# A change to a kernel

A Trainium2 kernel in Tile. Each change is traced through the code before it is run; then its result is given, and at the end why.

## The inputs

From the reference program:

~~~python
D_MODEL = 1024
BATCH = 1
SEQ = 1024
DEPTH = 1
CHUNK = 64
EPS = 1e-6
D_MIX = D_MODEL
D_A = D_MIX // 2
A_HEADS = 4
A_HEAD_DIM = D_A // A_HEADS
GMLP_BLOCK = 128
D_B = D_MIX - D_A
B_HEADS = 4
B_KEY_DIM = D_B // B_HEADS
B_VAL_DIM = D_B // B_HEADS
D_BK = B_HEADS * B_KEY_DIM
D_BV = B_HEADS * B_VAL_DIM
D_IN = 2 * D_A + 2 * D_BK + 2 * D_BV
N_GROUPS = 4
EXPERTS_PER_GROUP = 8
N_EXPERTS = N_GROUPS * EXPERTS_PER_GROUP
TOP_K_IN_GROUP = 2
D_EXPERT = D_MODEL // 2
MOE_BLOCK = 256
kernel_name = "hybrid_gmlp_hgrn2_hiermoe_block"
_drawn_inputs = setup_inputs
def setup_inputs(seed: int = 0) -> dict:
    key = jax.random.key(seed)
    ks = jax.random.split(key, 20)
    nrm = jax.random.normal
    f32 = jnp.float32
    d = D_MODEL
    return {
        "x": nrm(ks[0], (BATCH, SEQ, d), f32),
        "norm1_gain": 1.0 + 0.05 * nrm(ks[1], (DEPTH, d), f32),
        "w_in": nrm(ks[2], (DEPTH, d, D_IN), f32) * d ** -0.5,
        "gmlp_v_gain": 1.0 + 0.05 * nrm(ks[3], (DEPTH, D_A), f32),
        "gmlp_w_s": nrm(ks[4], (DEPTH, A_HEADS, GMLP_BLOCK, GMLP_BLOCK), f32) * 0.5 * GMLP_BLOCK ** -0.5,
        "gmlp_b_s": 1.0 + 0.1 * nrm(ks[5], (DEPTH, A_HEADS, GMLP_BLOCK), f32),
        "hgrn_lower_bounds": 0.1 * nrm(ks[6], (DEPTH + 1, D_BK), f32),
        "hgrn_out_gain": 1.0 + 0.05 * nrm(ks[7], (DEPTH, D_BV), f32),
        "w_out": nrm(ks[8], (DEPTH, D_MIX, d), f32) * D_MIX ** -0.5,
        "norm2_gain": 1.0 + 0.05 * nrm(ks[9], (DEPTH, d), f32),
        "w_group_router": nrm(ks[10], (DEPTH, d, N_GROUPS), f32) * d ** -0.5,
        "b_group_router": 0.01 * nrm(ks[11], (DEPTH, N_GROUPS), f32),
        "w_expert_router": nrm(ks[12], (DEPTH, d, N_EXPERTS), f32) * d ** -0.5,
        "b_expert_router": 0.01 * nrm(ks[13], (DEPTH, N_EXPERTS), f32),
        "w_gate": nrm(ks[14], (DEPTH, N_EXPERTS, d, D_EXPERT), f32) * d ** -0.5,
        "w_up": nrm(ks[15], (DEPTH, N_EXPERTS, d, D_EXPERT), f32) * d ** -0.5,
        "w_down": nrm(ks[16], (DEPTH, N_EXPERTS, D_EXPERT, d), f32) * D_EXPERT ** -0.5,
        "final_gain": 1.0 + 0.05 * nrm(ks[17], (d,), f32),
    }
def setup_inputs(seed=0):
    import zlib
    import numpy as np
    out = dict(_drawn_inputs(seed))
    spreads = {}
    factors = {'gmlp_v_gain': 3.264,
     'hgrn_lower_bounds': 4.891,
     'b_group_router': 8.0,
     'b_expert_router': 3.679}
    for name, (base, spread) in spreads.items():
        noise = np.random.default_rng([zlib.crc32(name.encode()), seed]).standard_normal(out[name].shape)
        drawn = base * np.exp(spread * noise) if base else spread * noise
        out[name] = __import__('jax').numpy.asarray(drawn.astype(out[name].dtype))
    for name, factor in factors.items():
        out[name] = (out[name] * factor).astype(out[name].dtype)
    return out
~~~

## The kernel

This version passes the check below. Parts that the changes do not touch are left out, as marked.

~~~python
from contextlib import ExitStack
import concourse.bass as bass
import concourse.tile as tile
from concourse import mybir
from concourse.bass import ds
from concourse._compat import with_exitstack
F32 = mybir.dt.float32
F32R = mybir.dt.float32r
BF16 = mybir.dt.bfloat16
I32 = mybir.dt.int32
AF = mybir.ActivationFunctionType
OP = mybir.AluOpType
AX = mybir.AxisListType
PSUM = bass.MemoryType.PSUM
DRAM = bass.MemoryType.DRAM
P = 128
S = 1024
D = 1024
KT = D // P
NT = S // P
DIN = 3072
CH = 64
H = 4
NE = 32
# ... lines 25 to 34 stand in the diff
@with_exitstack
def body(ctx, tc, x, norm1_gain, w_in, v_gain, w_s, b_s, lower, out_gain, w_out, norm2_gain,
         w_gr, b_gr, w_er, b_er, w_gate, w_up, w_down, final_gain, out):
    nc = tc.nc
    V, A, T, G = nc.vector, nc.scalar, nc.tensor, nc.gpsimd
    x2, out2 = x[0], out[0]
    w_in2, w_out2 = w_in[0], w_out[0]
    wg3, wu3, wd3 = w_gate[0], w_up[0], w_down[0]
    def bc(src, n):
        return bass.AP(tensor=src.tensor, offset=src.offset, ap=[[0, P], [1, n]])
# ... lines 45 to 51 stand in the diff
    ident = const([P, P], F32, "ident")
    V.memset(ident, 1.0)
    G.affine_select(ident, ident, pattern=[[1, P]], compare_op=OP.is_equal, fill=0.0, base=0, channel_multiplier=-1)
    upto = const([P, P], I32, "upto")
    V.memset(upto, 1)
    G.affine_select(upto, upto, pattern=[[1, P]], compare_op=OP.is_ge, fill=0, base=0, channel_multiplier=-1)
    before_f = const([P, P], F32, "before_f")
    V.memset(before_f, 1.0)
    G.affine_select(before_f, before_f, pattern=[[1, P]], compare_op=OP.is_gt, fill=0.0, base=0, channel_multiplier=-1)
    before = const([P, P], BF16, "before")
    V.tensor_copy(before, before_f)
    ones = const([P, P], BF16, "ones")
    V.memset(ones, 1.0)
    ones_f = const([P, 1], F32, "ones_f")
    V.memset(ones_f, 1.0)
    eps = const([P, 1], F32, "eps")
    V.memset(eps, EPS)
    down8 = const([P, EPG], F32, "down8")
    G.iota(down8, pattern=[[-1, EPG]], base=EPG, channel_multiplier=0, allow_small_or_imprecise_dtypes=True)
    base_row = const([P, NE], F32, "base_row")
    G.iota(base_row, pattern=[[CAP, NE]], base=0, channel_multiplier=0, allow_small_or_imprecise_dtypes=True)
    vg = const([P, 512], F32, "vg")
    nc.scalar.dma_start(vg, bc(v_gain, 512))
    og = const([P, 512], F32, "og")
    nc.scalar.dma_start(og, bc(out_gain, 512))
    bs = const([P, H, P], F32, "bs")
    nc.scalar.dma_start(bs.rearrange("p a b -> p (a b)"), bc(b_s, 512))
    wr = const([P, KT, NG + NE], F32, "wr")
    nc.scalar.dma_start(wr[:, :, 0:NG], w_gr[0].rearrange("(k p) c -> p k c", p=P))
    nc.scalar.dma_start(wr[:, :, NG:], w_er[0].rearrange("(k p) c -> p k c", p=P))
    rb = const([P, NG + NE], F32, "rb")
    nc.scalar.dma_start(rb[:, 0:NG], bc(b_gr, NG))
# ... lines 84 to 90 stand in the diff
    def bank(tag, bufs=1, dt=F32):
        return ps.tile([P, 512], dt, name=tag, tag=tag, bufs=bufs)
    wstack = ExitStack()
    wpool = wstack.enter_context(tc.tile_pool(name="wpool", bufs=9, side="left"))
    mixh = wstack.enter_context(tc.tile_pool(name="mixh", bufs=1, side="left"))
    mhi, mlo = {}, {}
    def mix_tiles(pool, k):
        mhi[k] = pool.tile([P, S], F32R, name=f"mhi{k}")
        mlo[k] = pool.tile([P, S], F32R, name=f"mlo{k}")
    for h in range(H):
        mix_tiles(mixh, 4 + h)
    n1stack = ExitStack()
    n1pool = n1stack.enter_context(tc.tile_pool(name="n1pool", bufs=1, side="right"))
    nh = n1pool.tile([P, KT, S], F32R, name="nh")
    nl = n1pool.tile([P, KT, S], F32R, name="nl")
    hst = ExitStack()
    hp = hst.enter_context(tc.tile_pool(name="hp", bufs=1, side="left"))
    g1 = hp.tile([P, D], F32, name="g1", tag="b")
    nc.scalar.dma_start(g1, bc(norm1_gain, D))
# ... lines 110 to 122 stand in the diff
    def head_src(h):
        def f(k):
            return bass.AP(tensor=w_in2.tensor, offset=w_in2.offset + k * P * DIN + 1024 + h * P,
                           ap=[[DIN, P], [512, 4], [1, P]])
        return f
    def pair_src(p):
        def f(k):
            return bass.AP(tensor=w_in2.tensor, offset=w_in2.offset + k * P * DIN + p * 256,
                           ap=[[DIN, P], [512, 2], [1, 256]])
        return f
    def rstd(ss, n, pool, name, w):
        r = pool.tile([P, w], F32, name=name)
        A.activation(r, ss, AF.Sqrt, bias=eps, scale=1.0 / n)
        V.reciprocal(r, r)
        return r
    chunk = load_chunk(head_src(0))
    for t in range(NT):
        xt = hp.tile([P, D], F32, name="xt", tag=("qe", "ke")[t % 2])
        nc.sync.dma_start(xt, rows(x2, t * P, P))
        sq = hp.tile([P, D], F32, name="n1", tag=("ki", "q")[t % 2])
        ss = hp.tile([P, 1], F32, name="ss", bufs=2)
        A.activation(sq, xt, AF.Square, accum_out=ss)
        r = rstd(ss, D, hp, "rs", 1)
        V.scalar_tensor_tensor(sq, xt, r, g1, op0=OP.mult, op1=OP.mult)
        for half in range(2):
            pt = bank("tp", 2).rearrange("p (a b) -> p a b", a=4)
            for k in range(4):
                T.transpose(pt[:, k, :], sq[:, (4 * half + k) * P:(4 * half + k + 1) * P], ident)
            hi = nh[:, 4 * half:4 * half + 4, t * P:(t + 1) * P]
            split(hi, nl[:, 4 * half:4 * half + 4, t * P:(t + 1) * P], pt)
    def mm3(acc, k, n, lh, ll, rh, rl):
        T.matmul(acc, lh, rh, start=k == 0, stop=False)
        T.matmul(acc, lh, rl, start=False, stop=False)
        T.matmul(acc, ll, rh, start=False, stop=k == n - 1)
    def proj_t(chunk, c0, half):
        acc = bank("acc", 3)
        for k in range(KT):
            hi, lo = chunk[k]
            ts = slice(512 * half, 512 * half + 512)
            mm3(acc, k, KT, hi[:, c0:c0 + P], lo[:, c0:c0 + P], nh[:, k, ts], nl[:, k, ts])
        return acc
    def proj_n(chunk, t):
        acc = bank("acc", 3)[:, :256]
        for k in range(KT):
            hi, lo = chunk[k]
# ... lines 168 to 179 stand in the diff
        V.tensor_tensor(lt[:, i], lt[:, i], lm, op=OP.subtract)
    A.activation(lt, lt, AF.Exp)
    V.tensor_tensor(lm, lt[:, 0], lt[:, 1], op=OP.add)
    V.reciprocal(lm, lm)
    lb = hp.tile([P, H], F32, name="lb")
    V.tensor_tensor(lb, lt[:, 0], lm, op=OP.mult)
    lb1 = hp.tile([P, H], F32, name="lb1")
    V.tensor_scalar(lb1, lb, -1.0, 1.0, op0=OP.mult, op1=OP.add)
    wst = const([P, H, P], F32, "wst")
    ws_n = hp.tile([P, H, P], F32, name="ws_n", tag="sq", bufs=2)
    nc.scalar.dma_start(ws_n, w_s[0].rearrange("g i j -> i g j"))
    wsp = bank("tp", 2).rearrange("p (a b) -> p a b", a=H)
    for g in range(H):
        T.transpose(wsp[:, g, :], ws_n[:, g, :], ident)
# ... lines 194 to 197 left out
    for i in range(2):
        s_t = hp.tile([P, 4, P], F32, name=f"sc{i}")
        V.memset(s_t, 0.0)
        sc.append(s_t)
    def head(h, chunk, nxt, natural_first):
        nat = hp.tile([P, NT, 2, P], F32, name="nat")
        def naturals():
            for t in range(NT):
                acc = proj_n(chunk, t)
                A.copy(nat[:, t], acc)
        if natural_first:
            naturals()
        kk = hp.tile([P, S], F32, name="kk")
        q = hp.tile([P, S], F32, name="q")
        for half in range(2):
            acc = proj_t(chunk, P, half)
            A.activation(kk[:, 512 * half:512 * half + 512], acc, AF.Sigmoid)
        for half in range(2):
            acc = proj_t(chunk, 0, half)
            qs = q[:, 512 * half:512 * half + 512]
            A.activation(qs, acc, AF.Sigmoid)
            V.tensor_tensor(qs, acc, qs, op=OP.mult)
# ... lines 220 to 222 left out
        b = hp.tile([P, S], F32, name="b")
        V.tensor_scalar(kk, kk, lb1[:, h:h + 1], lb[:, h:h + 1], op0=OP.mult, op1=OP.add)
        A.activation(b, kk, AF.Ln)
        V.tensor_scalar(kk, kk, -1.0, 1.0, op0=OP.mult, op1=OP.add)
        b8 = b.rearrange("p (c j) -> p c j", j=8)
        for j in range(1, 8):
            V.tensor_tensor(b8[:, :, j], b8[:, :, j], b8[:, :, j - 1], op=OP.add)
        tot = hp.tile([P, S // 8], F32, name="tot")
        V.tensor_copy(tot, b8[:, :, 7])
        t8 = tot.rearrange("p (c j) -> p c j", j=8)
        for j in range(1, 8):
            V.tensor_tensor(t8[:, :, j], t8[:, :, j], t8[:, :, j - 1], op=OP.add)
        b64 = b.rearrange("p (c j i) -> p c j i", j=8, i=8)
        V.tensor_tensor(b64[:, :, 1:], b64[:, :, 1:], t8[:, :, 0:7, None].to_broadcast([P, S // CH, 7, 8]), op=OP.add)
        bc64 = b.rearrange("p (c i) -> p c i", i=CH)
        b2 = b.rearrange("p (t c i) -> p t c i", c=2, i=CH)
        k2 = kk.rearrange("p (t c i) -> p t c i", c=2, i=CH)
        q2 = q.rearrange("p (t c i) -> p t c i", c=2, i=CH)
        ke = hp.tile([P, S], F32, name="ke")
        V.tensor_tensor(ke.rearrange("p (c i) -> p c i", i=CH), bc64,
                        bc64[:, :, CH // 2 - 1:CH // 2].to_broadcast([P, S // CH, CH]), op=OP.subtract)
        qe = hp.tile([P, S], F32, name="qe")
        A.activation(qe, ke, AF.Exp)
        V.tensor_tensor(qe, q, qe, op=OP.mult)
        A.activation(ke, ke, AF.Exp, scale=-1.0)
        V.tensor_tensor(ke, kk, ke, op=OP.mult)
        qo = hp.tile([P, NT, CH], F32, name="qo")
        A.activation(qo, b2[:, :, 1], AF.Exp)
        V.tensor_tensor(qo, qo, q2[:, :, 1], op=OP.mult)
        ko = hp.tile([P, NT, CH], F32, name="ko")
        V.tensor_tensor(ko, b2[:, :, 0, CH - 1:CH].to_broadcast([P, NT, CH]), b2[:, :, 0], op=OP.subtract)
        A.activation(ko, ko, AF.Exp)
        V.tensor_tensor(ko, ko, k2[:, :, 0], op=OP.mult)
# ... lines 256 to 261 left out
        V.tensor_tensor(ki, kk, ki, op=OP.mult)
# ... lines 263 to 265 left out
        V.tensor_tensor(b, q, b, op=OP.mult)
# ... lines 267 to 271 left out
        for half in range(2):
            kn = hp.tile([P, 4, P], F32, name="kn", bufs=2)
            pt = bank("tp", 2).rearrange("p (a b) -> p a b", a=4)
# ... lines 275 to 285 left out
            sm = sc[half]
            V.copy_predicated(sm, upto[:, None, :].to_broadcast([P, 4, P]), sp)
            up = bank("up").rearrange("p (a b) -> p a b", a=4)
            op = bank("op").rearrange("p (a b) -> p a b", a=4)
            for i in range(4):
                t = 4 * half + i
                vt = nat[:, t, 0]
                T.matmul(op[:, i], sm[:, i], vt, start=True, stop=state is None)
                if state is not None:
                    T.matmul(op[:, i], bt[:, t], state, start=False, stop=True)
                if t == NT - 1:
                    break
                T.matmul(up[:, i], kn[:, i], vt, start=True, stop=True)
                new = hp.tile([P, P], F32, name="state", bufs=2)
                if state is None:
                    V.tensor_copy(new, up[:, i])
                else:
                    V.scalar_tensor_tensor(new, state, dec[:, t:t + 1], up[:, i], op0=OP.mult, op1=OP.add)
                state = new
            sq = hp.tile([P, 4, P], F32, name="sq", bufs=2)
            A.activation(sq, op, AF.Square)
            ss = hp.tile([P, 4], F32, name="ss4", bufs=2)
            V.tensor_reduce(ss, sq, axis=AX.X, op=OP.add)
            r = rstd(ss, P, hp, "rs4", 4)
            for i in range(4):
                V.scalar_tensor_tensor(sq[:, i], op[:, i], r[:, i:i + 1], gs[:, 4 * half + i], op0=OP.mult, op1=OP.mult)
            pt = bank("tp", 2).rearrange("p (a b) -> p a b", a=4)
            for i in range(4):
                T.transpose(pt[:, i, :], sq[:, i], ident)
            hs = slice(512 * half, 512 * half + 512)
            split(mhi[4 + h][:, hs], mlo[4 + h][:, hs], pt.rearrange("p a b -> p (a b)"))
        return following
    for h in range(H):
        nsrc = head_src(h + 1) if h + 1 < H else pair_src(0)
        chunk = head(h, chunk, lambda: load_chunk(nsrc), h == 0)
    hst.close()
    mixg = wstack.enter_context(tc.tile_pool(name="mixg", bufs=1, side="left"))
    for g in range(H):
        mix_tiles(mixg, g)
    gst = ExitStack()
    gp = gst.enter_context(tc.tile_pool(name="gp", bufs=1, side="left"))
    def wout_src(c):
        def f(k):
            return w_out2[k * P:(k + 1) * P, c * 512:(c + 1) * 512]
        return f
    for p in range(2):
        gv = gp.tile([P, NT, 2, P], F32, name="gv")
        ss = gp.tile([P, NT * 2], F32, name="ssv")
        for t in range(NT):
            acc = proj_n(chunk, t)
            A.activation(gv[:, t], acc, AF.Gelu)
            for g in range(2):
                s_ = gp.tile([P, P], F32, name="scr", bufs=2)
                V.scalar_tensor_tensor(s_, gv[:, t, g], 1.0, gv[:, t, g], op0=OP.mult, op1=OP.mult,
                                       accum_out=ss[:, 2 * t + g:2 * t + g + 1])
        r = rstd(ss, P, gp, "rsv", NT * 2)
        for t in range(NT):
            for g in range(2):
                cc = (2 * p + g) * P
                V.scalar_tensor_tensor(gv[:, t, g], gv[:, t, g], r[:, 2 * t + g:2 * t + g + 1], vg[:, cc:cc + P],
                                       op0=OP.mult, op1=OP.mult)
        for half in range(2):
            for g in range(2):
                gg = 2 * p + g
                acc = proj_t(chunk, g * P, half)
                u = gp.tile([P, 512], F32, name="u", bufs=2)
                A.activation(u, acc, AF.Gelu)
                mp = bank("sp").rearrange("p (a b) -> p a b", a=4)
                for i in range(4):
                    T.matmul(mp[:, i], gv[:, 4 * half + i, g], wst[:, gg], start=True, stop=True)
                m = gp.tile([P, 4, P], F32, name="m", bufs=2)
                V.tensor_tensor(m, mp, bs[:, None, gg, :].to_broadcast([P, 4, P]), op=OP.add)
                V.tensor_tensor(u, u, m.rearrange("p a b -> p (a b)"), op=OP.mult)
                hs = slice(512 * half, 512 * half + 512)
                split(mhi[gg][:, hs], mlo[gg][:, hs], u)
# ... lines 361 to 424 stand in the diff
        el = small(EPG, "el")
        V.tensor_reduce(el, sel.rearrange("p g e -> p e g"), axis=AX.X, op=OP.add)
        m1, o1 = first_max(el, EPG, "a")
# ... lines 428 to 434 stand in the diff
            V.tensor_tensor(full, gob, o[:, None, :].to_broadcast([P, NG, EPG]), op=OP.mult)
# ... lines 436 to 457 stand in the diff
        V.reciprocal(w[:, 0:2], w[:, 0:2])
# ... lines 459 to 621 stand in the diff
        "w_gate", "w_up", "w_down", "final_gain"]
_OUTS = [((1, 1024, 1024), "float32")]
def kernel(**inputs):
    import numpy as _np
    import concourse.bacc as _bacc
    import concourse.tile as _tile
    from concourse import mybir as _mybir
    from concourse.bass_utils import run_bass_kernel_spmd as _run
    nc = _bacc.Bacc("TRN2", target_bir_lowering=False, num_devices=1)
    arrays, args = {}, []
    for name in _INS:
        a = _np.ascontiguousarray(inputs[name])
        arrays[f"in_{name}_dram"] = a
        args.append(nc.dram_tensor(f"in_{name}_dram", a.shape, _mybir.dt.from_np(a.dtype), kind="ExternalInput").ap())
    for i, (shape, dtype) in enumerate(_OUTS):
        dt = _mybir.dt.from_np(_np.dtype(dtype))
        args.append(nc.dram_tensor(f"out_{i}_dram", shape, dt, kind="ExternalOutput").ap())
# ... lines 639 to 642 left out
~~~

## The check

Each version is built for the chip and then run in the instruction-level simulator with its race detector on. The run must end, and the outputs must be finite and agree with the reference within bounds. A version can fail by a data race, a semaphore race, a deadlock, NaN or inf, wrong values, a read of memory that it has not written, or a refusal by the build. The simulator fills memory that was never written with NaN and refuses most reads of bytes that still belong to an earlier tile. Tile gives a tile its slot at its first write; tiles of one tag take their slots in the order in which the code first writes them, while other ready work may be reordered; a deadlock over slots is found when the kernel is built.

## Change 1, to the kernel above

~~~diff
--- before.py
+++ after.py
@@ -25,10 +25,14 @@
 NG = 4
 EPG = 8
 FE = 512
-CAP = S
 SLOTS = 128
-MAXOV = 2 * S // SLOTS
+CAP = S + SLOTS
+MAXOV = 2 * S // SLOTS + NE
 NONE = 4096
+FIXED = 3
+N256 = 2
+N128 = 11
+NRAW = 8
 EPS = 1e-6
 def rows(ap, first, n):
     return ap[first:first + n, :]
@@ -45,7 +49,7 @@
     dram = ctx.enter_context(tc.tile_pool(name="dram", bufs=1, space=DRAM))
     n2_d = dram.tile([S, D], F32, name="n2_d")
     tab_d = dram.tile([NE * CAP, 4], I32, name="tab_d")
-    y_d = dram.tile([2 * S, D], F32, name="y_d")
+    h_d = dram.tile([S, D], F32, name="h_d")
     consts = ctx.enter_context(tc.tile_pool(name="consts", bufs=1, side="left"))
     def const(shape, dt, name):
         return consts.tile(shape, dt, name=name)
@@ -84,7 +88,7 @@
     nc.scalar.dma_start(rb[:, NG:], bc(b_er, NE))
     pay = const([P, NT, 2, 4], I32, "pay")
     G.iota(pay[:, :, :, 0], pattern=[[P, NT], [0, 2]], base=0, channel_multiplier=1)
-    G.iota(pay[:, :, :, 1], pattern=[[2 * P, NT], [1, 2]], base=0, channel_multiplier=2)
+    V.memset(pay[:, :, :, 1], 0)
     V.memset(pay[:, :, :, 3], 0)
     psum = ExitStack()
     ps = psum.enter_context(tc.tile_pool(name="ps", bufs=1, space=PSUM))
@@ -110,13 +114,13 @@
     def split(hi, lo, raw):
         A.copy(hi, raw)
         V.tensor_tensor(lo, raw, hi.bitcast(F32), op=OP.subtract)
-    def load_chunk(src):
+    def load_chunk(src, pool=None):
         tiles = []
         for k in range(KT):
             r = wpool.tile([P, 512], F32, name="wraw", bufs=3)
             nc.sync.dma_start(r, src(k))
-            hi = wpool.tile([P, 512], F32R, name="whi")
-            lo = wpool.tile([P, 512], F32R, name="wlo")
+            hi = (pool or wpool).tile([P, 512], F32R, name="whi", bufs=8 if pool else 9)
+            lo = (pool or wpool).tile([P, 512], F32R, name="wlo", bufs=8 if pool else 9)
             split(hi, lo, r)
             tiles.append((hi, lo))
         return tiles
@@ -168,12 +172,16 @@
             ts = slice(P * t, P * t + P)
             mm3(acc, k, KT, nh[:, k, ts], nl[:, k, ts], hi[:, 256:512], lo[:, 256:512])
         return acc
-    l8 = hp.tile([8, P], F32, name="l8")
-    nc.scalar.dma_start(l8, lower.rearrange("l (h p) -> (l h) p", p=P))
+    l8 = hp.tile([16, P], F32, name="l8")
+    nc.scalar.dma_start(l8[0:8], lower.rearrange("l (h p) -> (l h) p", p=P))
+    nc.scalar.dma_start(l8[8:16], norm2_gain[0].rearrange("(k p) -> k p", p=P))
     lp = bank("tp", 2)
-    T.transpose(lp[:, :8], l8, ident[:8, :8])
+    T.transpose(lp[:, :16], l8, ident[:16, :16])
     lt = hp.tile([P, 2, H], F32, name="lt")
     V.tensor_copy(lt.rearrange("p a b -> p (a b)"), lp[:, :8])
+    g2c = const([P, KT], F32, "g2c")
+    V.tensor_copy(g2c, lp[:, 8:16])
+    V.tensor_tensor(wr, wr, g2c[:, :, None].to_broadcast([P, KT, NG + NE]), op=OP.mult)
     lm = hp.tile([P, H], F32, name="lm")
     V.tensor_tensor(lm, lt[:, 0], lt[:, 1], op=OP.max)
     for i in range(2):
@@ -361,64 +369,44 @@
         chunk = load_chunk(pair_src(1) if p == 0 else wout_src(0))
     gst.close()
     n1stack.close()
-    rest = ctx.enter_context(tc.tile_pool(name="rest", bufs=1, side="right"))
-    hres = []
-    for t in range(NT):
-        ht = rest.tile([P, D], F32, name=f"h{t}")
-        nc.sync.dma_start(ht, rows(x2, t * P, P))
-        hres.append(ht)
     rst = ExitStack()
-    rp = rst.enter_context(tc.tile_pool(name="rp", bufs=1, side="right"))
+    rp = rst.enter_context(tc.tile_pool(name="rp", bufs=1, side="right", reuse_waits="tile"))
     g2 = rp.tile([P, D], F32, name="g2")
     nc.scalar.dma_start(g2, bc(norm2_gain, D))
+    fill = rp.tile([P, 288], I32, name="fill")
+    V.memset(fill, NONE)
+    for i in range(NE * CAP * 4 // (P * 288)):
+        nc.gpsimd.dma_start(tab_d.rearrange("(i p r) c -> i p (r c)", p=P, r=72)[i], fill)
     korder = [4, 5, 6, 7, 0, 1, 2, 3]
-    fill = rp.tile([P, NE * CAP * 4 // P], I32, name="fill")
-    G.memset(fill, NONE)
-    pre = nc.gpsimd.dma_start(tab_d.rearrange("(p r) c -> p (r c)", p=P), fill)
-    def oproj(c, t, chunk):
-        acc = bank("acc", 3)
-        for j, k in enumerate(korder):
-            ts = slice(P * t, P * t + P)
-            hi, lo = chunk[k]
-            mm3(acc, j, KT, mhi[k][:, ts], mlo[k][:, ts], hi, lo)
-        V.tensor_tensor(hres[t][:, c * 512:(c + 1) * 512], hres[t][:, c * 512:(c + 1) * 512], acc, op=OP.add)
     asum = rp.tile([P, NE], BF16, name="asum", bufs=2)
     V.memset(asum, 0.0)
     scatters = []
-    def route(t, asum):
-        ht = hres[t]
-        n2 = rp.tile([P, D], F32, name="n2", bufs=2)
-        ss = rp.tile([P, 1], F32, name="ssr", bufs=2)
-        A.activation(n2, ht, AF.Square, accum_out=ss)
-        r = rstd(ss, D, rp, "rsr", 1)
-        V.scalar_tensor_tensor(n2, ht, r, g2, op0=OP.mult, op1=OP.mult)
-        nc.sync.dma_start(rows(n2_d, t * P, P), n2)
-        nt = rp.tile([P, KT, P], F32, name="n2t", bufs=2)
-        for half in range(2):
-            pt = bank("tp", 2).rearrange("p (a b) -> p a b", a=4)
-            for k in range(4):
-                T.transpose(pt[:, k, :], n2[:, (4 * half + k) * P:(4 * half + k + 1) * P], ident)
-            A.copy(nt[:, 4 * half:4 * half + 4], pt)
+    chunk2 = load_chunk(wout_src(1), rp)
+    def oproj_mm(t, c, part, acc):
+        ts = slice(P * t, P * t + P)
+        for j in range(4 * part, 4 * part + 4):
+            k = korder[j]
+            hi, lo = (chunk, chunk2)[c][k]
+            mm3(acc, j, KT, mhi[k][:, ts], mlo[k][:, ts], hi, lo)
+    def small(w, name, dt=F32):
+        return rp.tile([P, w], dt, name=name, bufs=2)
+    def first_max(vals, n, name):
+        mx = small(1, name + "m")
+        V.tensor_reduce(mx, vals, axis=AX.X, op=OP.max)
+        oh = small(n, name + "o")
+        V.scalar_tensor_tensor(oh, vals, mx, down8[:, 0:n], op0=OP.is_equal, op1=OP.mult)
+        m2 = small(1, name + "n")
+        V.tensor_reduce(m2, oh, axis=AX.X, op=OP.max)
+        V.tensor_scalar(oh, oh, m2, None, op0=OP.is_equal)
+        return mx, oh
+    def route_logits(t, ht, hT, r):
         lg = bank("sp")[:, :NG + NE]
         for k in range(KT):
-            T.matmul(lg, nt[:, k], wr[:, k], start=k == 0, stop=k == KT - 1)
-        def small(w, name, dt=F32):
-            return rp.tile([P, w], dt, name=name, bufs=2)
+            T.matmul(lg, hT[:, k], wr[:, k], start=k == 0, stop=k == KT - 1)
         L = small(NG + NE, "L")
-        V.tensor_tensor(L, lg, rb, op=OP.add)
+        V.scalar_tensor_tensor(L, lg, r, rb, op0=OP.mult, op1=OP.add)
         gl = L[:, 0:NG]
-        def first_max(vals, n, name):
-            mx = small(1, name + "m")
-            V.tensor_reduce(mx, vals, axis=AX.X, op=OP.max)
-            oh = small(n, name + "o")
-            V.scalar_tensor_tensor(oh, vals, mx, down8[:, 0:n], op0=OP.is_equal, op1=OP.mult)
-            m2 = small(1, name + "n")
-            V.tensor_reduce(m2, oh, axis=AX.X, op=OP.max)
-            V.tensor_scalar(oh, oh, m2, None, op0=OP.is_equal)
-            return mx, oh
         gm, goh = first_max(gl, NG, "g")
-        ex = small(NG + 1, "ex")
-        V.tensor_scalar(ex[:, 0:NG], gl, gm, None, op0=OP.subtract)
         sel = rp.tile([P, NG, EPG], F32, name="sel", bufs=2)
         gob = goh[:, :, None].to_broadcast([P, NG, EPG])
         V.tensor_tensor(sel, L[:, NG:].rearrange("p (g e) -> p g e", g=NG), gob, op=OP.mult)
@@ -428,7 +416,10 @@
         el2 = small(EPG, "el2")
         V.scalar_tensor_tensor(el2, o1, -3.0e38, el, op0=OP.mult, op1=OP.add)
         m2, o2 = first_max(el2, EPG, "b")
+        ex = small(NG + 1, "ex")
+        V.tensor_scalar(ex[:, 0:NG], gl, gm, None, op0=OP.subtract)
         V.tensor_tensor(ex[:, NG:NG + 1], m2, m1, op=OP.subtract)
+        A.activation(ex, ex, AF.Exp)
         oh = []
         for i, o in enumerate((o1, o2)):
             full = rp.tile([P, NG, EPG], F32, name=f"full{i}", bufs=2)
@@ -436,22 +427,13 @@
             oh.append(full.rearrange("p g e -> p (g e)"))
         at = small(NE, "at", BF16)
         V.tensor_tensor(at, oh[0], oh[1], op=OP.add)
+        return ex, oh, at
+    def route_rank(t, asum, ex, oh, at):
         rk = bank("up")[:, :NE]
         T.matmul(rk, before, at, start=True, stop=False)
         T.matmul(rk, ones, asum, start=False, stop=True)
         new = rp.tile([P, NE], BF16, name="asum", bufs=2)
         V.tensor_tensor(new, asum, at, op=OP.add)
-        row = small(NE, "row")
-        V.tensor_tensor(row, rk, base_row, op=OP.add)
-        idx = []
-        for i in range(2):
-            scr = small(NE, "scr2")
-            rf = small(1, f"rf{i}")
-            V.scalar_tensor_tensor(scr, oh[i], 1.0, row, op0=OP.mult, op1=OP.mult, accum_out=rf)
-            ri = small(1, f"ri{i}", I32)
-            V.tensor_copy(ri, rf)
-            idx.append(ri)
-        A.activation(ex, ex, AF.Exp)
         w = small(4, "w")
         V.tensor_reduce(w[:, 0:1], ex[:, 0:NG], axis=AX.X, op=OP.add)
         V.tensor_scalar(w[:, 1:2], ex[:, NG:NG + 1], 1.0, None, op0=OP.add)
@@ -459,163 +441,340 @@
         pf = pay.bitcast(F32)
         V.tensor_tensor(pf[:, t, 0, 2:3], w[:, 0:1], w[:, 1:2], op=OP.mult)
         V.tensor_tensor(pf[:, t, 1, 2:3], pf[:, t, 0, 2:3], ex[:, NG:NG + 1], op=OP.mult)
+        row = small(NE, "row")
+        V.tensor_tensor(row, rk, base_row, op=OP.add)
         for i in range(2):
+            scr = small(NE, "scr2")
+            rf = small(1, f"rf{i}")
+            V.scalar_tensor_tensor(scr, oh[i], 1.0, row, op0=OP.mult, op1=OP.mult, accum_out=rf)
+            ri = small(1, f"ri{i}", I32)
+            V.tensor_copy(ri, rf)
             st = nc.gpsimd.indirect_dma_start(
-                out=tab_d[:, :], out_offset=bass.IndirectOffsetOnAxis(ap=idx[i][:, :1], axis=0),
+                out=tab_d[:, :], out_offset=bass.IndirectOffsetOnAxis(ap=ri[:, :1], axis=0),
                 in_=pay[:, t, i, :], in_offset=None)
             for other in scatters:
                 tc.declare_no_dep(st.ins, other.ins, reason="every row is written once")
             scatters.append(st)
         return new
-    for t in range(NT):
-        oproj(0, t, chunk)
-    chunk = load_chunk(wout_src(1))
-    for t in range(NT):
-        oproj(1, t, chunk)
-        asum = route(t, asum)
+    man = ExitStack()
+    man.enter_context(tc.manual_schedule())
+    st8 = {}
+    def tile_h(t):
+        ht = rp.tile([P, D], F32, name="ht", bufs=3)
+        nc.scalar.dma_start(ht, rows(x2, t * P, P))
+        return ht
+    def post(t, ht):
+        n2 = rp.tile([P, D], F32, name="n2", bufs=2)
+        ss = rp.tile([P, 1], F32, name="ssr", bufs=2)
+        A.activation(n2, ht, AF.Square, accum_out=ss)
+        r = rstd(ss, D, rp, "rsr", 1)
+        return n2, r
+    def transposes(t, ht):
+        hT = rp.tile([P, KT, P], F32, name="hT", bufs=2)
+        for half in range(2):
+            pt = bank("tp", 2).rearrange("p (a b) -> p a b", a=4)
+            for k in range(4):
+                T.transpose(pt[:, k, :], ht[:, (4 * half + k) * P:(4 * half + k + 1) * P], ident)
+            A.copy(hT[:, 4 * half:4 * half + 4], pt)
+        return hT
+    hts = {0: tile_h(0), 1: tile_h(1)}
+    for t in range(NT + 1):
+        if t + 2 < NT:
+            hts[t + 2] = tile_h(t + 2)
+        if t < NT:
+            acc0 = bank("acc", 3)
+            oproj_mm(t, 0, 0, acc0)
+        if t > 0:
+            hT = transposes(t - 1, hts[t - 1])
+        if t < NT:
+            oproj_mm(t, 0, 1, acc0)
+            V.tensor_tensor(hts[t][:, 0:512], hts[t][:, 0:512], acc0, op=OP.add)
+        if t > 0:
+            n2, r = st8[t - 1]
+            rt = route_logits(t - 1, hts[t - 1], hT, r)
+        if t < NT:
+            acc1 = bank("acc", 3)
+            oproj_mm(t, 1, 0, acc1)
+            oproj_mm(t, 1, 1, acc1)
+        if t > 0:
+            asum = route_rank(t - 1, asum, *rt)
+        if t < NT:
+            V.tensor_tensor(hts[t][:, 512:], hts[t][:, 512:], acc1, op=OP.add)
+            st8[t] = post(t, hts[t])
+            n2, r = st8[t]
+            V.scalar_tensor_tensor(n2, hts[t], r, g2, op0=OP.mult, op1=OP.mult)
+            nc.gpsimd.dma_start(rows(n2_d, t * P, P), n2)
+            nc.gpsimd.dma_start(rows(h_d, t * P, P), hts[t])
+    def col(w, name, dt=F32):
+        return const([NE, w], dt, name)
     cp = bank("sp")
-    T.matmul(cp[:NE, 0:1], asum, ones[:, 0:1], start=True, stop=True)
-    cnt = const([NE, 1], I32, "cnt")
-    nb = const([NE, 1], F32, "nb")
-    V.tensor_scalar(cnt, cp[:NE, 0:1], -1.0, None, op0=OP.add)
-    V.tensor_single_scalar(cnt, cnt, 7, op=OP.arith_shift_right)
-    V.tensor_scalar(nb, cnt, 0.0, None, op0=OP.max)
+    T.matmul(cp[:NE, 0:NE], ones[:, 0:NE], asum, start=True, stop=True)
+    T.matmul(cp[:NE, 64:65], asum, ones[:, 0:1], start=True, stop=True)
+    ecol = col(1, "ecol")
+    erow = col(NE, "erow")
+    jj = col(MAXOV, "jj")
+    key, keyr, frow, fcol = col(1, "key"), col(NE, "keyr"), col(NE, "frow"), col(1, "fcol")
+    G.iota(ecol, pattern=[[0, 1]], base=0, channel_multiplier=1, allow_small_or_imprecise_dtypes=True)
+    G.iota(erow, pattern=[[1, NE]], base=0, channel_multiplier=0, allow_small_or_imprecise_dtypes=True)
+    G.iota(jj, pattern=[[1, MAXOV]], base=0, channel_multiplier=0, allow_small_or_imprecise_dtypes=True)
+    for src, f in ((ecol, fcol), (erow, frow)):
+        V.tensor_scalar(f, src, float(FIXED), 65536.0, op0=OP.is_lt, op1=OP.mult)
+        V.tensor_tensor(f, f, src, op=OP.subtract)
+    V.scalar_tensor_tensor(key, cp[:NE, 64:65], 32.0, fcol, op0=OP.mult, op1=OP.add)
+    V.scalar_tensor_tensor(keyr, cp[:NE, 0:NE], 32.0, frow, op0=OP.mult, op1=OP.add)
+    fx = col(1, "fx")
+    fxr = col(NE, "fxr")
+    V.tensor_scalar(fx, ecol, float(FIXED), -32.0, op0=OP.is_lt, op1=OP.mult)
+    V.tensor_scalar(fxr, erow, float(FIXED), -32.0, op0=OP.is_lt, op1=OP.mult)
+    V.scalar_tensor_tensor(key, cp[:NE, 64:65], fx, key, op0=OP.mult, op1=OP.add)
+    V.tensor_tensor(fxr, cp[:NE, 0:NE], fxr, op=OP.mult)
+    V.tensor_tensor(keyr, keyr, fxr, op=OP.add)
+    pos = col(1, "pos")
+    gt = col(NE, "gt")
+    V.tensor_scalar(gt, keyr, key, None, op0=OP.is_gt)
+    V.tensor_reduce(pos, gt, axis=AX.X, op=OP.add)
+    poh = col(NE, "poh")
+    V.tensor_scalar(poh, erow, pos, None, op0=OP.is_equal)
+    op_ = bank("op")
+    T.matmul(op_[:1, 0:NE], ecol, poh, start=True, stop=True)
+    ordi = const([1, NE], I32, "ordi")
+    V.tensor_copy(ordi, op_[:1, 0:NE])
+    cap = col(1, "cap")
+    c2 = col(1, "c2")
+    V.tensor_scalar(cap, pos, float(FIXED + N256 + N128), 64.0, op0=OP.is_lt, op1=OP.mult)
+    V.tensor_scalar(c2, pos, float(FIXED + N256), 128.0, op0=OP.is_lt, op1=OP.mult)
+    V.tensor_tensor(cap, cap, c2, op=OP.add)
+    V.tensor_scalar(c2, pos, float(FIXED), -128.0, op0=OP.is_lt, op1=OP.mult)
+    V.tensor_tensor(cap, cap, c2, op=OP.add)
+    V.tensor_scalar(cap, cap, 64.0, None, op0=OP.add)
+    nbi = col(1, "nbi", I32)
+    nb = col(1, "nb")
+    V.tensor_tensor(nb, cp[:NE, 64:65], cap, op=OP.subtract)
+    V.tensor_scalar(nbi, nb, float(SLOTS - 1), 0.0, op0=OP.add, op1=OP.max)
+    V.tensor_single_scalar(nbi, nbi, 7, op=OP.arith_shift_right)
+    V.tensor_copy(nb, nbi)
     pp = bank("up")
     T.matmul(pp[:NE, 0:1], before_f[:NE, :NE], nb, start=True, stop=True)
-    lo = const([NE, 2], F32, "lo")
+    lo = col(2, "lo")
     V.tensor_copy(lo[:, 0:1], pp[:NE, 0:1])
     V.tensor_tensor(lo[:, 1:2], lo[:, 0:1], nb, op=OP.add)
-    jj = const([NE, MAXOV], F32, "jj")
-    G.iota(jj, pattern=[[1, MAXOV]], base=0, channel_multiplier=0, allow_small_or_imprecise_dtypes=True)
-    ecol = const([NE, 1], F32, "ecol")
-    G.iota(ecol, pattern=[[0, 1]], base=0, channel_multiplier=1, allow_small_or_imprecise_dtypes=True)
-    ind = const([NE, MAXOV], F32, "ind")
-    tm = const([NE, MAXOV], F32, "tm")
+    ind = col(MAXOV, "ind")
+    tm = col(MAXOV, "tm")
     V.tensor_scalar(ind, jj, lo[:, 0:1], None, op0=OP.is_ge)
     V.tensor_scalar(tm, jj, lo[:, 1:2], None, op0=OP.is_lt)
     V.tensor_tensor(ind, ind, tm, op=OP.mult)
-    V.tensor_scalar(tm, jj, lo[:, 0:1], None, op0=OP.subtract)
-    er = const([NE, 1], F32, "er")
-    V.tensor_scalar(er, ecol, float(CAP), float(SLOTS), op0=OP.mult, op1=OP.add)
-    V.tensor_scalar(tm, tm, float(SLOTS), er, op0=OP.mult, op1=OP.add)
-    V.tensor_tensor(tm, tm, ind, op=OP.mult)
+    V.tensor_scalar(tm, jj, lo[:, 0:1], float(SLOTS), op0=OP.subtract, op1=OP.mult)
+    er = col(1, "er")
+    V.scalar_tensor_tensor(er, ecol, float(CAP), cap, op0=OP.mult, op1=OP.add)
+    V.scalar_tensor_tensor(tm, tm, er, ind, op0=OP.add, op1=OP.mult)
     ovp = bank("op")
     T.matmul(ovp[:1, 0:MAXOV], ecol, ind, start=True, stop=True)
-    T.matmul(ovp[:1, 32:32 + MAXOV], ones_f[:NE], tm, start=True, stop=True)
-    T.matmul(ovp[:1, 64:65], ones_f[:NE], nb, start=True, stop=True)
-    ovi = const([1, 65], I32, "ovi")
+    T.matmul(ovp[:1, 64:64 + MAXOV], ones_f[:NE], tm, start=True, stop=True)
+    T.matmul(ovp[:1, 128:129], ones_f[:NE], nb, start=True, stop=True)
+    ovi = const([1, 129], I32, "ovi")
     V.memset(ovi, 0)
     V.tensor_copy(ovi[:, 0:MAXOV], ovp[:1, 0:MAXOV])
-    V.tensor_copy(ovi[:, 32:32 + MAXOV], ovp[:1, 32:32 + MAXOV])
-    V.tensor_copy(ovi[:, 64:65], ovp[:1, 64:65])
+    V.tensor_copy(ovi[:, 64:64 + MAXOV], ovp[:1, 64:64 + MAXOV])
+    V.tensor_copy(ovi[:, 128:129], ovp[:1, 128:129])
     rst.close()
     wstack.close()
     psum.close()
     est = ExitStack()
     ep = est.enter_context(tc.tile_pool(name="ep", bufs=1, side="left", reuse_waits="tile"))
-    eps_ = est.enter_context(tc.tile_pool(name="eps", bufs=1, space=PSUM, reuse_waits="tile"))
+    ps2 = est.enter_context(tc.tile_pool(name="ps2", bufs=1, space=PSUM, reuse_waits="tile"))
     xgs = []
-    for i in range(2):
+    for i in range(4):
         xt = ep.tile([P, D], F32, name=f"xg{i}")
         V.memset(xt, 0.0)
         xgs.append(xt)
-    yscat = []
-    def granule(src):
-        r = ep.tile([P, 2048], F32, name="eraw", bufs=9)
-        nc.sync.dma_start(r, src)
-        parts = []
-        for c in range(2):
-            hi = ep.tile([P, 1024], F32R, name="ehi", bufs=4)
-            lo = ep.tile([P, 1024], F32R, name="elo", bufs=4)
-            split(hi, lo, r[:, 1024 * c:1024 * c + 1024])
-            parts.append((hi, lo))
-        return parts
-    def expert(n, row0, wgs, wus, wds, in_loop=False):
-        sl = ep.tile([P, 4], I32, name="sl", bufs=3)
-        nc.gpsimd.dma_start(sl, row0)
-        xg = xgs[n % 2]
-        nc.gpsimd.indirect_dma_start(
-            out=xg, out_offset=None, in_=n2_d[:, :],
-            in_offset=bass.IndirectOffsetOnAxis(ap=sl[:, 0:1], axis=0), bounds_check=S - 1, oob_is_err=False)
-        xh = ep.tile([P, KT, P], F32R, name="xh", bufs=2)
-        xl = ep.tile([P, KT, P], F32R, name="xl", bufs=2)
-        xv = xg.rearrange("p (c k) -> p k c", k=KT)
-        for half in range(2):
-            pt = eps_.tile([P, 4, P], F32, name="xt", bufs=2)
+    nblk = [0]
+    SP, POOL = mybir.EngineType.SP, mybir.EngineType.Pool
+    def acc2():
+        return ps2.tile([P, 512], F32, name="acc2", bufs=6)
+    def tp2():
+        return ps2.tile([P, 4, P], F32, name="tp2", bufs=2)
+    def slots(st, row, m):
+        sl = ep.tile([P, 4], I32, name="sl", bufs=8)
+        nc.sync.dma_start(sl[:m], tab_d[row, :])
+        st["sl"].append((sl, m))
+    def gather(st):
+        for sl, m in st["sl"]:
+            xg = xgs[nblk[0] % 4]
+            nblk[0] += 1
+            nc.gpsimd.indirect_dma_start(
+                out=xg[:m], out_offset=None, in_=n2_d[:, :],
+                in_offset=bass.IndirectOffsetOnAxis(ap=sl[:m, 0:1], axis=0), bounds_check=S - 1, oob_is_err=False)
+            st["xg"].append(xg)
+    def xT(st):
+        for (sl, m), xg in zip(st["sl"], st["xg"]):
+            xh = ep.tile([P, KT, P], F32R, name="xh", bufs=3)
+            xl = ep.tile([P, KT, P], F32R, name="xl", bufs=3)
+            xv = xg.rearrange("p (c k) -> p k c", k=KT)
+            for half in range(2):
+                pt = tp2()
+                for k in range(4):
+                    T.transpose(pt[:, k, :m], xv[:m, 4 * half + k, :], ident[:m, :m])
+                hs = slice(4 * half, 4 * half + 4)
+                split(xh[:, hs, :m], xl[:, hs, :m], pt[:, :, :m])
+            st["x"].append((xh, xl))
+    def hT_(st):
+        for (sl, m), hh in zip(st["sl"], st["h"]):
+            hv = hh.rearrange("p (c k) -> p k c", k=4)
+            pt = tp2()
             for k in range(4):
-                T.transpose(pt[:, k, :], xv[:, 4 * half + k, :], ident)
-            hs = slice(4 * half, 4 * half + 4)
-            split(xh[:, hs], xl[:, hs], pt)
-        def project(src, name):
-            acc = eps_.tile([P, FE], F32, name=name, tag=name, bufs=1)
-            w3 = src.rearrange("(p k) f -> p k f", k=KT)
-            for half in range(2):
-                parts = granule(w3[:, 4 * half:4 * half + 4, :].rearrange("p k f -> p (k f)"))
-                for k in range(4):
-                    kk = 4 * half + k
-                    hi, lo = parts[k // 2]
-                    fs = slice((k % 2) * FE, (k % 2 + 1) * FE)
-                    mm3(acc, kk, KT, xh[:, kk], xl[:, kk], hi[:, fs], lo[:, fs])
-            return acc
-        ga = project(wgs, "ga")
-        hh = ep.tile([P, FE], F32, name="hh", bufs=2)
-        A.activation(hh, ga, AF.Silu)
-        ua = project(wus, "ua")
-        V.tensor_tensor(hh, ua, hh, op=OP.mult)
-        hv = hh.rearrange("p (c k) -> p k c", k=4)
-        pt = eps_.tile([P, 4, P], F32, name="htp", bufs=1)
-        for k in range(4):
-            T.transpose(pt[:, k, :], hv[:, k, :], ident)
-        hhi = ep.tile([P, 4, P], F32R, name="hhi", bufs=2)
-        hlo = ep.tile([P, 4, P], F32R, name="hlo", bufs=2)
-        split(hhi, hlo, pt)
-        ya = [eps_.tile([P, 512], F32, name=f"ya{c}") for c in range(2)]
-        w3 = wds.rearrange("(p k) d -> p k d", k=4)
-        for half in range(2):
-            parts = granule(w3[:, 2 * half:2 * half + 2, :].rearrange("p k d -> p (k d)"))
-            for k in range(2):
-                kk = 2 * half + k
-                hi, lo = parts[k]
+                T.transpose(pt[:, k, :m], hv[:m, k, :], ident[:m, :m])
+            hhi = ep.tile([P, 4, P], F32R, name="hhi", bufs=3)
+            hlo = ep.tile([P, 4, P], F32R, name="hlo", bufs=3)
+            split(hhi[:, :, :m], hlo[:, :, :m], pt[:, :, :m])
+            st["hT"].append((hhi, hlo))
+    def w_ap(w, e, k):
+        src = w[e] if isinstance(e, int) else w[ds(e, 1)].rearrange("o r c -> (o r) c")
+        return src.rearrange("(p k) c -> p (k c)", k=k)
+    def raw(st, which, half):
+        w, k = ((wg3, 8), (wu3, 8), (wd3, 4))[which]
+        r = ep.tile([P, 2048], F32, name="eraw", bufs=NRAW)
+        nc.sync.dma_start(r, w_ap(w, st["e"], k)[:, 2048 * half:2048 * half + 2048])
+        return r
+    def esplit(r, c):
+        hi = ep.tile([P, 1024], F32R, name="ehi", bufs=4)
+        lo = ep.tile([P, 1024], F32R, name="elo", bufs=4)
+        split(hi, lo, r[:, 1024 * c:1024 * c + 1024])
+        return hi, lo
+    def unit_mm(st, which, q, hi, lo):
+        if q == 0:
+            n = 2 if which == 2 else 1
+            st["acc"][which] = [[acc2() for _ in range(n)] for _ in st["sl"]]
+        for b, (sl, m) in enumerate(st["sl"]):
+            acc = st["acc"][which][b]
+            if which < 2:
+                xh, xl = st["x"][b]
+                for k in range(2):
+                    kk = 2 * q + k
+                    fs = slice(k * FE, (k + 1) * FE)
+                    mm3(acc[0][:m], kk, KT, xh[:, kk, :m], xl[:, kk, :m], hi[:, fs], lo[:, fs])
+            else:
+                hhi, hlo = st["hT"][b]
                 for c in range(2):
                     cs = slice(c * 512, c * 512 + 512)
-                    mm3(ya[c], kk, 4, hhi[:, kk], hlo[:, kk], hi[:, cs], lo[:, cs])
-        y = ep.tile([P, D], F32, name="y", bufs=2)
-        wt = sl.bitcast(F32)[:, 2:3]
-        for c in range(2):
-            A.mul(y[:, c * 512:(c + 1) * 512], ya[c], wt)
-        st = nc.gpsimd.indirect_dma_start(
-            out=y_d[:, :], out_offset=bass.IndirectOffsetOnAxis(ap=sl[:, 1:2], axis=0),
-            in_=y, in_offset=None, bounds_check=2 * S - 1, oob_is_err=False)
-        if not in_loop:
-            for other in yscat:
-                tc.declare_no_dep(st.ins, other.ins, reason="every row is written once")
-            yscat.append(st)
-    for e in range(NE):
-        expert(e, tab_d[e * CAP:e * CAP + SLOTS, :], wg3[e], wu3[e], wd3[e])
-    n_ov = nc.values_load(ovi[:, 64:65], min_val=0, max_val=MAXOV)
+                    mm3(acc[c][:m], q, 4, hhi[:, q, :m], hlo[:, q, :m], hi[:, cs], lo[:, cs])
+    def unit_post(st, which, q):
+        if q < 3:
+            return
+        for b, (sl, m) in enumerate(st["sl"]):
+            acc = st["acc"][which][b]
+            if which == 0:
+                hh = ep.tile([P, FE], F32, name="hh", bufs=3)
+                A.activation(hh[:m], acc[0][:m], AF.Silu)
+                st["h"].append(hh)
+            elif which == 1:
+                hh = st["h"][b]
+                V.tensor_tensor(hh[:m], acc[0][:m], hh[:m], op=OP.mult)
+            else:
+                y = ep.tile([P, D], F32, name="y", bufs=2)
+                wt = sl.bitcast(F32)[:m, 2:3]
+                for c in range(2):
+                    A.mul(y[:m, c * 512:(c + 1) * 512], acc[c][:m], wt)
+                nc.gpsimd.indirect_dma_start(
+                    out=h_d[:, :], out_offset=bass.IndirectOffsetOnAxis(ap=sl[:m, 0:1], axis=0),
+                    in_=y[:m], in_offset=None, bounds_check=S - 1, oob_is_err=False, compute_op=OP.add)
+    def new_step(e):
+        return dict(e=e, sl=[], xg=[], x=[], h=[], hT=[], acc={})
+    steps = []
+    for s_ in range(NE):
+        cap_ = SLOTS if s_ < FIXED else 256 if s_ < FIXED + N256 else 128 if s_ < FIXED + N256 + N128 else 64
+        steps.append((s_, [(o, min(SLOTS, cap_ - o)) for o in range(0, cap_, SLOTS)]))
+    sts = {}
+    def start_step(s_):
+        n, blocks = steps[s_]
+        if s_ < FIXED:
+            e, base = s_, s_ * CAP
+        else:
+            e = nc.values_load(ordi[:, s_:s_ + 1], engines=[SP], min_val=0, max_val=NE - 1)
+            base = e * CAP
+        st = sts[s_] = new_step(e)
+        for o, m in blocks:
+            slots(st, slice(base + o, base + o + m) if s_ < FIXED else ds(base + o, m), m)
+    units = []
+    for s_ in range(NE + 1):
+        if s_ < NE:
+            units += [("G", s_, 0, q) for q in range(2)]
+        if s_ > 0:
+            units += [("hT", s_ - 1)]
+        if s_ < NE:
+            units += [("G", s_, 0, q) for q in range(2, 4)]
+        if s_ > 0:
+            units += [("D", s_ - 1, 2, q) for q in range(4)]
+        if s_ + 1 < NE:
+            units += [("xT", s_ + 1)]
+        if s_ < NE:
+            units += [("U", s_, 1, q) for q in range(4)]
+    wunits = [u for u in units if len(u) == 4]
+    raws, splits = {}, {}
+    LOADS, SPLITS = 2 * NRAW, 3
+    def ensure(i, ahead_split):
+        for j in range(i, min(i + LOADS, len(wunits))):
+            _, s_, which, q = wunits[j]
+            if j not in raws:
+                if s_ not in sts:
+                    start_step(s_)
+                if q % 2 == 0:
+                    raws[j] = raw(sts[s_], which, q // 2)
+                else:
+                    raws[j] = raws[j - 1]
+        for j in range(i, min(i + SPLITS + 1, len(wunits))):
+            if j not in splits:
+                splits[j] = esplit(raws[j], wunits[j][3] % 2)
+    ensure(0, 0)
+    gather(sts[0])
+    xT(sts[0])
+    i = 0
+    for u in units:
+        if u[0] == "hT":
+            hT_(sts[u[1]])
+        elif u[0] == "xT":
+            xT(sts[u[1]])
+        else:
+            ensure(i, 0)
+            _, s_, which, q = u
+            if which == 0 and q == 0 and s_ + 1 < NE:
+                if s_ + 1 not in sts:
+                    start_step(s_ + 1)
+                gather(sts[s_ + 1])
+            unit_mm(sts[s_], which, q, *splits[i])
+            unit_post(sts[s_], which, q)
+            i += 1
+    man.close()
+    n_ov = nc.values_load(ovi[:, 128:129], min_val=0, max_val=MAXOV)
     with tc.For_i(0, n_ov, 1) as j:
-        e = nc.values_load(ovi[:, ds(j, 1)], engines=[mybir.EngineType.SP], min_val=0, max_val=NE - 1)
-        r0 = nc.values_load(ovi[:, ds(j + 32, 1)], engines=[mybir.EngineType.Pool], min_val=0, max_val=NE * CAP - SLOTS)
-        def pick(w):
-            return w[ds(e, 1)].rearrange("o r c -> (o r) c")
-        expert(0, tab_d[ds(r0, SLOTS), :], pick(wg3), pick(wu3), pick(wd3), in_loop=True)
+        e = nc.values_load(ovi[:, ds(j, 1)], engines=[SP], min_val=0, max_val=NE - 1)
+        r0 = nc.values_load(ovi[:, ds(j + 64, 1)], engines=[SP], min_val=0, max_val=NE * CAP - SLOTS)
+        st = new_step(e)
+        slots(st, ds(r0, SLOTS), SLOTS)
+        nblk[0] = 0
+        gather(st)
+        xT(st)
+        for which in range(3):
+            if which == 2:
+                hT_(st)
+            for q in range(4):
+                if q % 2 == 0:
+                    r = raw(st, which, q // 2)
+                unit_mm(st, which, q, *esplit(r, q % 2))
+                unit_post(st, which, q)
     est.close()
     fst = ExitStack()
-    fp = fst.enter_context(tc.tile_pool(name="fp", bufs=3, side="left"))
+    fp = fst.enter_context(tc.tile_pool(name="fp", bufs=4, side="left"))
     fg = fp.tile([P, D], F32, name="fg", bufs=1)
     nc.scalar.dma_start(fg, bc(final_gain, D))
-    yv = y_d.rearrange("(t p k) d -> t p (k d)", p=P, k=2)
     for t in range(NT):
-        yt = fp.tile([P, 2 * D], F32, name="yt")
-        nc.sync.dma_start(yt, yv[t])
-        V.tensor_tensor(yt[:, :D], yt[:, :D], yt[:, D:], op=OP.add)
-        V.tensor_tensor(yt[:, :D], yt[:, :D], hres[t], op=OP.add)
+        yt = fp.tile([P, D], F32, name="yt")
+        nc.sync.dma_start(yt, rows(h_d, t * P, P))
         ss = fp.tile([P, 1], F32, name="fss")
-        A.activation(yt[:, D:], yt[:, :D], AF.Square, accum_out=ss)
+        ot = fp.tile([P, D], F32, name="ot")
+        A.activation(ot, yt, AF.Square, accum_out=ss)
         r = rstd(ss, D, fp, "frs", 1)
-        ot = fp.tile([P, D], F32, name="ot")
-        V.scalar_tensor_tensor(ot, yt[:, :D], r, fg, op0=OP.mult, op1=OP.mult)
-        nc.sync.dma_start(rows(out2, t * P, P), ot)
+        V.scalar_tensor_tensor(ot, yt, r, fg, op0=OP.mult, op1=OP.mult)
+        nc.scalar.dma_start(rows(out2, t * P, P), ot)
     fst.close()
 _INS = ["x", "norm1_gain", "w_in", "gmlp_v_gain", "gmlp_w_s", "gmlp_b_s", "hgrn_lower_bounds", "hgrn_out_gain",
         "w_out", "norm2_gain", "w_group_router", "b_group_router", "w_expert_router", "b_expert_router",
~~~

### Trace

1. Hunks in order.
 - Constants: CAP becomes 1152, MAXOV 48; FIXED, N256, N128, NRAW are new.
 - DRAM: `y_d` is replaced by `h_d` [1024,1024].
 - `pay` column 1 becomes zero.
 - `load_chunk` takes an optional pool.
 - `l8` grows to 16 rows, and `g2c` scales `wr`.
 - Output projection and routing: `rp` holds `ht` (bufs=3), `n2`, `hT`, `chunk2`; issue is under `tc.manual_schedule()`.
 - Counts: a ranking of experts gives `ordi`, `cap`, `nb`, `ovi`.
 - Experts: a unit list with tags `sl` 8, `xh`/`xl` 3, `hh` 3, `hhi`/`hlo` 3, `eraw` 8, `ehi`/`elo` 4, `acc2` 6, `tp2` 2.
 - Overflow loop and the final norm read and write `h_d`.

2. Table fill. `NE * CAP * 4 // (P * 288)` is 147456 / 36864 = 4. The view `(i p r) c` with p=128, r=72 has i=4 and rows of 288 words, so all 36864 rows are covered. The last possible written row is 31*1152+1023 = 36735. For the overflow, the largest start for an expert with cap c is base + c + 128j below base + 1024, so 128 more rows stay within 1152. Bounds hold.

3. Folded gain. `wr[p,k,:]` belongs to feature k*128+p. `l8[8:16]` holds norm2_gain as k rows of p, and its transpose puts it at `lp[:, 8:16]`, copied to `g2c[p,k]`. The logits are then `lg*r + rb`, which equals the old expression up to rounding. Both DMAs write `l8` before the transpose of 16 rows. PSUM reads here are one per VectorE instruction.

4. Space. The head phase gains about 1.5 KiB of constants. The printed `hp` tags give roughly 51 KiB, `wpool` 42, `mixh` 32, `n1pool` 64, constants about 13, near 202 of 208 KiB; some `hp` lines are left out, so the total is not exact, but the growth is small. In the expert phase: eraw 64, ehi+elo 32, xg 16, xh+xl 24, y 8, hh 6, hhi+hlo 12 KiB, so 162 plus constants. PSUM: 2+3+1+1+1 = 8 banks before, 6+2 = 8 after. All fit.

5. Operands. `T.matmul(cp[:NE, 0:NE], ones[:, 0:NE], asum)` is bf16 on both sides with K=128 and sums asum columns on 32 rows. Accumulation by `compute_op=OP.add` is issued from GpSimd, as the Trainium skill's DMA page demands. Empty slots carry index 4096, beyond `bounds_check=S - 1`, so they are dropped. Within one expert each token appears once, so the destination indices are unique in one DMA. Scatters of different blocks have no `declare_no_dep`, so they remain ordered.

6. Ranking. Experts 0..2 have frow 65536 - e, and the count term 32n is cancelled by `fx` = -32, so they take positions 0..2. Others sort by 32n - e, distinct for e in 0..31. `pos` is a permutation. Caps: positions 0..2: 64+128-128+64 = 128. Positions 3,4: 64+128+64 = 256. Positions 5..15: 128. The rest: 64. These agree with `cap_`. The add in `nbi` gives ceil after the shift by 7.

7. Slots of `ht`, bufs=3. At t=1 the code calls `tile_h(3)` while tiles 0, 1, 2 exist, and tile 0 is still read by `transposes(0, ht0)` later in the same trip. Question: does the DMA on the ACT queue block its own release? PE must run part 0 of `oproj_mm(1,0,...)` and then eight transposes into two `tp` banks; neither needs an ACT instruction behind the DMA, since both banks were released by earlier copies. By engine queues it can progress; if manual scheduling assigns slots in strict global program order, it cannot. The printed text does not decide which, so this stays a possible fault only.

8. Raw and split slots. `LOADS` = 16 units, two per raw, so 8 raws. At odd i the new raw takes the slot of the pair (i-1, i), both of whose splits were issued at ensure(i-1) or before. `ehi` has 4 slots: at ensure(i) splits i..i+3 are live and split i+3 takes the slot of i-1, whose matmuls are already issued. That is exact and fits.

9. `sl`: step s+2 starts at U(s) q=1, after D(s-1), so at most three steps live, 2+2+1 = 5 of 8. `acc2`: in step 4, G(4) takes 2 and D(3) takes 4, six in all, and U(4) comes after. `hh`: hT(3) comes before G(4) q=3. These hold.

10. `xh`, bufs=3. Blocks per step: 1,1,1 for steps 0..2, then 2 for step 3 and 2 for step 4. The unit order for s_=3 is G(3) q0,q1; hT(2); G(3) q2,q3; D(2) q0..3; xT(4); U(3) q0..3.
 - xT(3) runs within step 2: live x2, x3a, x3b, three tiles. Fits.
 - xT(4) runs before U(3): x3a and x3b are still wanted by `xh, xl = st["x"][b]` for which=1. x4a takes the slot of x2, free since U(2). x4b needs a fourth slot, so it needs the release of x3a.

11. Can x4b simply wait? Its first write is `A.copy(hi, raw)` in `split`, on ScalarE, waiting on U(3)'s last matmul with x3a, at q=3. PE itself can pass: the four transposes of each half of x4b go to the two `tp2` banks freed by x4a's splits. PE then reaches U(3). The wunits index within step 3 puts U q0..q3 at 8..11. ensure at index 7 has issued splits up to index 10, so q0, q1, q2 have their operands. The split of index 11 is issued by `ensure` at index 8, which is after `xT(sts[4])` in the code. Its `A.copy` stands behind the x4b copy on ScalarE, and the Trainium skill's TensorE page states that queue is strict FIFO.
 - Cycle: ACT copy of x4b → release of x3a → PE U(3) q3 → ACT copy of split 11 → behind ACT copy of x4b.

12. Could reordering break the cycle? The whole region lies between `man.enter_context(tc.manual_schedule())` and `man.close()`, whose name and use fix the written order. The freed-by-block view does not help either: x3a is a full tile, and G and U both read all of `xh[:, kk]` for kk 0..7, with kk 6,7 at q=3. The cycle does not depend on data, because the step shapes are static.

13. The rest, briefly. The overflow loop uses one block at a time and splits in turn. The final phase reads `h_d` after the accumulates through tracked dependencies. Neither is met before the slot cycle.

14. Weighing: numbers, bounds and banks hold. The `xh`/`xl` tags need four slots across steps 3 and 4 but have three, and the wait closes a cycle through ScalarE under written order; the `ht` tag may meet the same kind of fault earlier. The forecast is a deadlock, expected at build. The remaining doubt is how strictly manual scheduling keeps the order.

Verdict before the run: it deadlocks (chance of passing: 17 in 100).

### Result

The version deadlocked.

~~~text
DeadlockException: Deadlock detected!
Tile xh_5544 (needed by I-5551, InstTensorCopy from kernel.py::115) is waiting for a slot of tag 'xh' (without tag= or offset=, a tile's tag is its name) of pool 'ep' (bufs=3); all of that tag's slots are held by xh_5295, xh_5311, xh_5528.
Tile eraw_5624 (needed by I-5625, InstDMACopy from kernel.py::636) is waiting for a slot of tag 'eraw' (without tag= or offset=, a tile's tag is its name) of pool 'ep' (bufs=8); all of that tag's slots are held by eraw_5277, eraw_5352, eraw_5374, eraw_5411, eraw_5454, eraw_5488, eraw_5510, eraw_5590.
If the tiles on a line above must be live at the same time, raise bufs= for their tag or give some of them another tag.
  line 798, in kernel: with _tile.TileContext(nc) as tc:
~~~

## Trying a fix

Steps 10 and 11 found this cycle. `xh_5544` is x4b; `xh_5295` and `xh_5311` are x3a and x3b, `xh_5528` is x4a. `eraw_5277` holds U(3) q2 and q3, so `eraw_5624` waits for blocked split 11. Both `xh` and `xl` need a fourth slot.

~~~diff
--- before.py
+++ after.py
@@ -608,6 +608,6 @@
     def xT(st):
         for (sl, m), xg in zip(st["sl"], st["xg"]):
-            xh = ep.tile([P, KT, P], F32R, name="xh", bufs=3)
-            xl = ep.tile([P, KT, P], F32R, name="xl", bufs=3)
+            xh = ep.tile([P, KT, P], F32R, name="xh", bufs=4)
+            xl = ep.tile([P, KT, P], F32R, name="xl", bufs=4)
             xv = xg.rearrange("p (c k) -> p k c", k=KT)
             for half in range(2):
~~~

Four slots hold both blocks of steps 3 and 4, so x4b takes a slot whose readers all stand earlier in the code. The pool `ep` grows by 8 KiB, from 162 to 170 plus constants, which fits. Recounted, `eraw`, `ehi`, `sl`, `hh`, `hhi` and `acc2` wait only on earlier instructions. The code after scheduling has not been run yet, and a hidden race, register limit or wrong value remains possible; a pass is more likely than not. Chance of passing: 77 in 100.

The patched version passed the check.

The run confirms that four slots of `xh` and `xl` let the build order the instructions and that the outputs pass; the patched version was not run on a chip. The patch cures the fault and keeps the change whole, with `xT` of the next step still ahead of the `U` units. It gives up 8 KiB of SBUF per partition. The two lines were tested together, so neither is proven alone.

## Why change 1 failed

The deciding rule is a slot count from the code: a tile needs a slot at its first write, and where `tc.manual_schedule()` keeps the written order, a wait for that slot is safe only if the reads that free it do not depend on work queued behind the waiting write. ScalarE's queue is strict FIFO by the Trainium skill's TensorE page.

Before the change, `expert` handled one block and issued its `project` calls before the next call wrote `xh`, so two slots sufficed.

On a chip. The build stops while the instructions are being ordered, so no program exists and nothing reaches a chip.

The trace in hindsight. The forecast of a deadlock was right, by the real cause. Steps 10 and 11 decided it, and both hold.

Step 7's doubt about `ht` with `bufs=3` is settled: the message does not name that tag, and the patched version keeps it and builds. Step 12 partly rested on a guess, that `tc.manual_schedule()` keeps the written order; the result bears it out. Step 4's total for the head phase leaned partly on omitted lines. Step 14 kept that doubt about the order as the remaining one.

To carry over. When a software-pipelined order prepares the next step's tiles before the current step's last reads, add up the blocks of both neighbouring steps, at the largest pair, against `bufs` of the tag. Then check whether the instruction that would free a slot needs work queued behind the blocked first write on the same engine.
